# A change to a kernel

A Trainium2 kernel in raw Bass. Each change is traced through the code before it is run; then its result is given, and at the end why.

## The inputs

From the reference program:

~~~python
D_MODEL = 1024
BATCH = 1
SEQ = 256
DEPTH = 1
DEC_BATCH = 8
DEC_SEQ = 8
PAST_LEN = 2048
PAGE_SIZE = 128
N_META = 16
HEAD_DIM = 64
A_WIDTH = D_MODEL // 2
A_HEADS = A_WIDTH // HEAD_DIM
B_WIDTH = D_MODEL // 2
B_HEADS = B_WIDTH // HEAD_DIM
W_LORA = 64
A_LORA = 64
G_LORA = 128
A_PROJ = 3 * A_WIDTH + W_LORA + A_LORA + G_LORA
B_PROJ = 3 * B_WIDTH + B_HEADS
P_TOTAL = A_PROJ + B_PROJ + 2 * D_MODEL
N_GROUPS = 4
EXP_PER_GROUP = 8
N_EXPERTS = N_GROUPS * EXP_PER_GROUP
TOP_K_IN_GROUP = 2
EXPERT_FF = D_MODEL // 4
Q_BLOCK = 128
RMS_EPS = 1e-6
GN_EPS = 64e-5
NEG_INF = -1e30
kernel_name = 'rwkv7_fox_gated_hier_moe_step'
~~~

The reference program's inputs, by name, type and shape:

~~~text
x_prompt: float32 [1, 256, 1024]
x_sample: float32 [8, 8, 1024]
cache_k: float32 [1, 160, 128, 8, 64]
cache_v: float32 [1, 160, 128, 8, 64]
cache_logf: float32 [1, 160, 128, 8]
state_rwkv: float32 [1, 8, 8, 64, 64]
state_shift: float32 [1, 8, 1792]
page_table: int32 [8, 16]
meta_tokens: float32 [16, 1024]
ln1_w: float32 [1, 1024]
w_in: float32 [1, 1024, 5384]
rwkv_mu: float32 [1, 1792]
rwkv_w0: float32 [1, 512]
rwkv_w2: float32 [1, 64, 512]
rwkv_a0: float32 [1, 512]
rwkv_a2: float32 [1, 64, 512]
rwkv_g2: float32 [1, 128, 512]
rwkv_k_k: float32 [1, 512]
rwkv_k_a: float32 [1, 512]
rwkv_r_k: float32 [1, 8, 64]
rwkv_lnx_w: float32 [1, 512]
rwkv_lnx_b: float32 [1, 512]
fox_q_norm: float32 [1, 64]
fox_k_norm: float32 [1, 64]
fox_f_bias: float32 [1, 8]
proj_a: float32 [1, 512, 1024]
proj_b: float32 [1, 512, 1024]
w_out: float32 [1, 1024, 1024]
ln2_w: float32 [1, 1024]
router_grp: float32 [1, 1024, 4]
router_exp: float32 [1, 1024, 32]
exp_w1: float32 [1, 32, 1024, 256]
exp_w3: float32 [1, 32, 1024, 256]
exp_w2: float32 [1, 32, 256, 1024]
ln_f: float32 [1024]
~~~

## The kernel

This version passes the check below. Parts that the changes do not touch are left out, as marked.

~~~python
import math
import concourse.bass as bass
from concourse import mybir
from contextlib import ExitStack
DM, SEQ, NMETA, HD = 1024, 256, 16, 64
DB, DS = 8, 8
PAGE, NPAGES = 128, 16
AW = BW = DM // 2
NH = AW // HD
NPAIR = NH // 2
LORA, GL = 64, 128
AP_ = 3 * AW + 2 * LORA + GL
# ... lines 13 to 15 left out
NS = DB * DS
T = LP + NS
P = 128
# ... lines 19 to 28 left out
SLOTS, SLOT = 8, 2048
# ... lines 30 to 62 left out
def build(nc, A, O):
# ... lines 64 to 68 left out
    def S(name):
        if name not in sems:
            sems[name] = nc.alloc_semaphore(name=name)
        return sems[name]
# ... lines 73 to 76 left out
    with ctx:
        NF = 53000
        arena = ctx.enter_context(nc.sbuf_tensor("arena", [P, NF], f32))
        pt_row = ctx.enter_context(nc.sbuf_tensor("pt_row", [1, DB * NPAGES], i32))
        pt_col = ctx.enter_context(nc.sbuf_tensor("pt_col", [P, 1], i32))
        bank = [ctx.enter_context(nc.psum_tensor(f"bank{i}", [P, 512], f32)) for i in range(8)]
        slot = [arena[:, i * SLOT:(i + 1) * SLOT] for i in range(SLOTS)]
        full = [S(f"slot_full{i}") for i in range(SLOTS + 7)]
        keep = Space(arena, SLOTS * SLOT, NF)
# ... lines 86 to 105 left out
        tail = NF - 4 * SLOT
        wslot = slot + [arena[:, base + i * SLOT:base + (i + 1) * SLOT] for i in range(3)]
        wslot += [arena[:, tail + i * SLOT:tail + (i + 1) * SLOT] for i in range(4)]
        assert 3 * SLOT <= ATILES * ZC + NPAIR * T
        ln_row = A["ln_rows"]
# ... lines 111 to 137 left out
        def page_numbers(sp, s, b):
            return [sp.value_load(pt_row[0:1, bass.ds(b * NPAGES + 4 * (s % 4) + n, 1)], min_val=0,
                                  max_val=A["ck"].shape[0] - 1) for n in range(4)]
        def load_pages(sp, s, pages):
            src = A["ck"] if s < 4 else A["cv"]
            for n in range(4):
                sp.dma_start(slot[s][:, n * BW:(n + 1) * BW],
                             src[bass.ds(pages[n], 1)].rearrange("a p n -> (a p) n")).then_inc(full[s], 16)
        def merge_load(n):
            if n >= 12:
                return A["w_out"][n - 12]
            dd, part = divmod(n, 3)
            return A["w_proj"][dd] if part == 2 else A["w_gate"][2 * dd + part]
        def expert_load(sp, q, part, j):
            s = QE * part + j
            sp.dma_start(wslot[s], A["w_exp"][QE * q + j, part]).then_inc(full[s], 16)
        zslots = [(0, 1), (2, 3), (4, 5)]
        aslots = [6, 7, 0, 1, 2, 3, 4]
        with nc.Block("proj") as block:
            @block.sync
            def _(sp):
                sp.dma_start(xt[0:NMETA, 0, :], A["meta"]).then_inc(S("x_in0"), 16)
                sp.dma_start(xt[NMETA:P, 0, :], A["xp"][0:P - NMETA, :]).then_inc(S("x_in0"), 16)
                sp.dma_start(xt[:, 1, :], A["xp"][P - NMETA:2 * P - NMETA, :]).then_inc(S("x_in1"), 16)
                sp.dma_start(xt[0:NMETA, 2, :], A["xp"][2 * P - NMETA:SEQ, :]).then_inc(S("x_in2"), 16)
                sp.dma_start(xt[NMETA:ROWS[2], 2, :], A["xs"]).then_inc(S("x_in2"), 16)
                sp.dma_start(lnb, ln_row[0, :].partition_broadcast(P)).then_inc(S("ln_in"), 16)
                for c, pair in enumerate(zslots):
                    for half, s in enumerate(pair):
                        sp.dma_start(slot[s], A["w_zb"][c, half]).then_inc(full[s], 16)
                for c, s in enumerate(aslots):
                    if s < 6:
                        sp.wait_ge(S("zb_ps"), 3 * (s // 2) + 3)
                    sp.dma_start(slot[s], A["w_za"][c]).then_inc(full[s], 16)
# ... lines 172 to 177 left out
            def _(pool):
# ... lines 179 to 231 left out
                nc.gpsimd.dma_start(A["cn_dram"], cn_tm[NMETA:ROWS[2], :]).then_inc(S("cn_out"), 16)
                pool.wait_ge(S("cn_out"), 16)
                nc.gpsimd.dma_start(cn8, A["cn_dram"].rearrange("(b t) h -> t b h", t=DS)).then_inc(S("cn_in"), 16)
# ... lines 235 to 249 left out
            def _(act):
                ch = Chain(act, S("act_self"))
                act.dma_start(prm_rows[0:NPRM, :], A["prm"]).then_inc(S("prm_in"), 16)
                act.dma_start(wf, A["w_f"]).then_inc(S("wf_in"), 16)
                act.dma_start(shift_tm, A["shift"]).then_inc(S("shift_in"), 16)
                act.dma_start(qkn, A["qkn"].partition_broadcast(P)).then_inc(S("fp_in"), 16)
                act.dma_start(fb, A["fb"].partition_broadcast(P)).then_inc(S("fp_in"), 16)
                act.dma_start(pt_row[:, :], A["pt"]).then_inc(S("pt_in"), 16)
                act.dma_start(pt_col[:, :], A["pt"].rearrange("a n -> n a")).then_inc(S("pt_in"), 16)
# ... lines 259 to 265 left out
                for i, n in enumerate(ROWS):
                    act.wait_ge(S("xT_ps"), 2 * i + 2)
                    nc.scalar.activation(xnT[:, 4:8, i * P:i * P + n],
                                         bank[2 * i + 1][:, :].rearrange("p (k t) -> p k t", k=4)[:, :, 0:n],
                                         ACT.Copy).then_inc(S("xnT_b"), 1)
                for c in range(3):
                    for i, n in enumerate(ROWS):
                        q = 3 * c + i
                        act.wait_ge(S("zb_ps"), q + 1)
                        nc.scalar.activation(zb[0:n, i, c * BW:(c + 1) * BW], bank[q % 6][0:n, :],
                                             ACT.Copy).then_inc(S("zb_sb"), 1)
# ... lines 277 to 288 left out
                for j in range(1, ATILES, 2):
                    act.wait_ge(S("za_ps"), j + 1)
                    b = bank[j % 4]
                    nc.scalar.activation(za[:, j, 1:1 + LP], b[:, 0:LP], ACT.Copy)
                    nc.scalar.activation(za[:, j, 1 + LP:ZC].rearrange("p (b c) -> p b c", b=DB)[:, :, 1:],
                                         b[:, LP:T].rearrange("p (b c) -> p b c", b=DB), ACT.Copy)\
                        .then_inc(S("za_sb_odd"), 1)
                for i, n in enumerate(ROWS):
                    act.wait_ge(S("qkT_ps"), 2 * i + 2)
                    nc.scalar.activation(qkT[:, 4:8, i * P:i * P + n],
                                         bank[4 + (2 * i + 1) % 3][:, :].rearrange("p (k t) -> p k t", k=4)[:, :, 0:n],
                                         ACT.Copy).then_inc(S("qkT_b"), 1)
            @block.tensor
            def _(pe):
# ... lines 303 to 322 left out
                for c, pair in enumerate(zslots):
                    for s in pair:
                        ring.fills[s] += 1
                        pe.wait_ge(full[s], 16 * ring.fills[s])
                    for i, n in enumerate(ROWS):
# ... lines 328 to 330 left out
                        for k in range(KT):
                            w = slot[pair[k // 4]].rearrange("p (k n) -> p k n", k=4)
# ... lines 333 to 343 left out
                for c, s in enumerate(aslots):
                    ring.fills[s] += 1
                    pe.wait_ge(full[s], 16 * ring.fills[s])
                    w = slot[s].rearrange("p (k n) -> p k n", k=KT)
# ... lines 348 to 477 left out
        with nc.Block("fox") as block:
# ... lines 479 to 532 left out
            def _(act):
                with act.Fori(0, NPAIR) as g:
# ... lines 535 to 539 left out
                    for m, (e, i) in enumerate(cases):
                        nq, nk = NQ[i], NK[i]
                        act.wait_ge(S("fpt_ps"), g * C + m + 1)
                        if i < 2:
                            nc.scalar.activation(fpt[:, m, 0:i + 1, :], bank[6 + m % 2][:, 0:(i + 1) * P]
                                                 .rearrange("p (t q) -> p t q", q=P), ACT.Copy)\
                                .then_inc(S("fpt_sb"), 1)
                        else:
                            nc.scalar.activation(fpt[:, m, 0:2, 0:nq], bank[6 + m % 2][:, 0:2 * P]
                                                 .rearrange("p (t q) -> p t q", q=P)[:, :, 0:nq], ACT.Copy)
                            nc.scalar.activation(fpt[0:NMETA, m, 2, 0:nq], bank[6 + m % 2][0:NMETA, 2 * P:2 * P + nq],
                                                 ACT.Copy).then_inc(S("fpt_sb"), 1)
# ... lines 552 to 597 left out
        with nc.Block("rwkv_pre") as block:
            @block.sync
            def _(sp):
                sp.dma_start(lora, A["lora"]).then_inc(S("lora_in"), 16)
# ... lines 602 to 635 left out
            def _(act):
# ... lines 637 to 649 left out
                for g in range(NPAIR):
                    act.wait_ge(S("g_ps"), g + 1)
                    nc.scalar.activation(gate[:, g, :], bank[g][:, 0:T], ACT.Copy).then_inc(S("gate_sb"), 1)
# ... lines 653 to 746 left out
        with nc.Block("rwkv_pairs") as block:
            @block.sync
            def _(sp):
                sview = A["state"].rearrange("b (g h) v k -> g b v h k", h=2)
# ... lines 751 to 933 left out
            def _(act):
                with act.Fori(0, NPAIR) as g:
                    act.wait_ge(S("alT_ps"), g + 1)
                    nc.scalar.activation(rr[:, :, 0].rearrange("p j h k -> p j (h k)"), b3(0), ACT.Copy, scale=-1.0)\
                        .then_inc(S("al_sb"), 1)
                    act.wait_ge(S("vT_ps"), g + 1)
                    nc.scalar.activation(vtm, b3(1), ACT.Copy).then_inc(S("vtm_sb"), 1)
                    act.wait_ge(S("beT_ps"), g + 1)
                    nc.scalar.activation(betm, b3(0), ACT.Copy).then_inc(S("betm_sb"), 1)
                    act.wait_ge(S("keT_ps"), g + 1)
                    nc.scalar.activation(ketm, b3(1), ACT.Copy).then_inc(S("betm_sb"), 1)
                    act.wait_ge(S("bv_ps"), g + 1)
                    nc.scalar.activation(rr[:, :, 1], bank[2][:, 0:NT * P].rearrange("p (j h v) -> p j h v", j=NT, h=2),
                                         ACT.Copy, scale=-1.0).then_inc(S("bv_sb"), 1)
                    act.wait_ge(S("rw_free"), g + 1)
                    for n, (mt, m) in enumerate(((x2t, x2), (x1t, x1), (x2t, None))):
                        for h in range(2):
# ... lines 951 to 953 left out
                            nc.scalar.activation(mt[:, h], b3(6 + h), ACT.Copy).then_inc(S("sqt_sb"), 1)
                        if m is not None:
                            for h in range(2):
                                act.wait_ge(S("sq_ps"), g * 4 + 2 * n + h + 1)
                                nc.scalar.activation(m[:, h], b3(h), ACT.Copy).then_inc(S("sq_sb"), 1)
                    act.wait_ge(S("st_ps"), g + 2)
                    for h in range(2):
                        r = slice(h * HD, (h + 1) * HD)
                        nc.scalar.activation(s0bd[r, :, r], bank[0][r, :].rearrange("p (b v) -> p b v", b=DB), ACT.Copy)\
                            .then_inc(S("s0_sb"), 1)
                    act.wait_ge(S("wt_ps"), g + 1)
                    nc.scalar.activation(wt, b3(1), ACT.Copy).then_inc(S("wt_sb"), 1)
                    act.wait_ge(S("ox_ps"), g + 1)
                    nc.scalar.activation(otmp, bank[4][:, 0:T], ACT.Copy).then_inc(S("ox_sb"), 1)
                    for i, (lo, hi) in enumerate(((0, 4), (4, 8), (8, 9))):
                        act.wait_ge(S("so_ps"), g * 3 + i + 1)
                        nc.scalar.activation(sout[:, lo:hi, :], bank[5 + i][0:HD, 0:(hi - lo) * P]
                                             .rearrange("p (i t) -> p i t", t=P), ACT.Copy).then_inc(S("so_sb"), 1)
# ... lines 972 to 1014 left out
                    for c in range(NCH):
                        j, r, s = c // 8, slice(32 * (c % 8 // 2), 32 * (c % 8 // 2) + 32), c % 2
                        dve.wait_ge(S("u_ps"), g * NCH + c + 1)
                        nc.vector.scalar_tensor_tensor(out=um2[r, j, s, :], in0=bank[c % 2][r, 0:P],
                                                       scalar=cm2[r, s:s + 1], in1=xm2[r, j, s, :],
                                                       op0=mult, op1=add).then_inc(S("um_ready"), 1)
                        dve.wait_ge(S("s_ps"), g * NCH + c + 1)
                        for h in range(2):
                            d = slice(h * HD, (h + 1) * HD)
                            st = nc.vector.scalar_tensor_tensor(out=sbd[d, (c + 1) % 2, d], in0=sbd[d, c % 2, d],
                                                                scalar=ppend[d, c:c + 1], in1=bank[2 + c % 2][d, d],
                                                                op0=mult, op1=add)
                        st.then_inc(S("s_ready"), 1)
                    dve.wait_ge(S("us_ready"), g * 2 + 2)
                    ch(nc.vector.tensor_reduce(ut, us.rearrange("p b v -> p v b"), AX.X, add))
                    dve.wait_ge(S("uu_raw"), g + 1)
                    nc.vector.tensor_tensor(uu[:, 2, :], uu[:, 2, :], ut, add).then_inc(S("uu_ready"), 1)
                    dve.wait_ge(S("s_ready"), g * NCH + NCH)
                    for h in range(2):
                        d = slice(h * HD, (h + 1) * HD)
                        ch(nc.vector.tensor_copy(snew[d, 0, :], sbd[d, NCH % 2, d]))
                        ch(nc.vector.tensor_tensor(snew[d, 1:, :], s0bd[d, :, d], bc(ppend[d, NCH:], 2, HD), mult))
                        for q in range(2):
                            dve.wait_ge(S("sn_ps"), g * 2 + q + 1)
                            v = snew[d, 1 + 4 * q:5 + 4 * q, :]
                            ch(nc.vector.tensor_tensor(v, v, bank[6 + q][d, :].rearrange("p (b v) -> p b v", b=4)[:, :, d],
                                                       add))
                    dve.sem_inc(S("snew_ready"), 1)
                    dve.wait_ge(S("ocd_ps"), g + 1)
                    dve.wait_ge(S("ox_sb"), g + 1)
                    for j, n in enumerate(ROWS):
                        c = slice(j * P, j * P + n)
                        o = nc.vector.tensor_tensor(ar[:, AL, bass.ds(g, 1), c].rearrange("p a t -> p (a t)"),
                                                    bank[j][:, 0:n], otmp[:, c], add)
                        if j < NT - 1:
                            ch(o)
                    ch(o)
                    dve.sem_inc(S("o_ready"), 1)
                    assert ch.n == per, ch.n
        retire()
        low = Space(arena, base, base + ATILES * ZC)
        oo = low(NPAIR, T)
        osq = low(NPAIR, T)
        oT = lambda g: ar[:, AL, g, 0:T]
        with nc.Block("rwkv_post") as block:
            @block.tensor
            def _(pe):
                for g in range(NPAIR):
                    nc.tensor.matmul(bank[g][:, 0:T], headones, oT(g), start=True, stop=True)\
                        .then_inc(S("om_ps"), 1)
                for g in range(NPAIR):
                    pe.wait_ge(S("osq_ready"), g + 1)
                    nc.tensor.matmul(bank[4 + g][:, 0:T], headones, osq[:, g, :], start=True, stop=True)\
                        .then_inc(S("ov_ps"), 1)
            @block.scalar
            def _(act):
                for g in range(NPAIR):
                    act.wait_ge(S("oc_ready"), g + 1)
                    nc.scalar.activation(osq[:, g, :], oo[:, g, :], ACT.Square).then_inc(S("osq_ready"), 1)
                act.wait_ge(S("ov_ready"), 1)
                nc.scalar.activation(osq, osq, ACT.Sqrt).then_inc(S("ort_ready"), 1)
            @block.vector
            def _(dve):
                ch = Chain(dve, S("post_dve"))
                for g in range(NPAIR):
                    dve.wait_ge(S("om_ps"), g + 1)
                    nc.vector.scalar_tensor_tensor(out=oo[:, g, :], in0=bank[g][:, 0:T], scalar=-1.0 / HD, in1=oT(g),
                                                   op0=mult, op1=add).then_inc(S("oc_ready"), 1)
                dve.wait_ge(S("oc_ready"), 4)
                for g in range(NPAIR):
                    dve.wait_ge(S("ov_ps"), g + 1)
                    ch(nc.vector.tensor_scalar(osq[:, g, :], bank[4 + g][:, 0:T], 1.0 / HD, GN_EPS, mult, add))
                dve.sem_inc(S("ov_ready"), 1)
                dve.wait_ge(S("ort_ready"), 1)
                ch(nc.vector.reciprocal(f4(osq), f4(osq)))
                ch(nc.vector.tensor_tensor(oo, oo, osq, mult))
                for g in range(NPAIR):
                    ch(nc.vector.tensor_scalar(oo[:, g, :], oo[:, g, :], prm[:, LNW + g:LNW + g + 1],
                                               prm[:, LNB + g:LNB + g + 1], mult, add))
                ch(nc.vector.tensor_tensor(oo, oo, bonus, add))
# ... lines 1095 to 1128 stand in the diff
            return s[:, n * BW:(n + 1) * BW]
        with nc.Block("cache") as block:
            @block.sync
            def _(sp):
                sp.dma_start(vnew[:, 0, :], A_vs[0]).then_inc(S("vnew_in0"), 16)
                for b in range(1, DB):
# ... lines 1135 to 1152 stand in the diff
                ch = Chain(pool, S("cache_pool"))
                nc.gpsimd.indirect_dma_start(lfg, None, A["clf"], bass.IndirectOffsetOnAxis(ap=pt_col[:, 0:1], axis=0))\
                    .then_inc(S("lfg_in"), 16)
                ch(nc.gpsimd.memset(tri_key, 1.0))
                ch(nc.gpsimd.affine_select(out=tri_key, in_=tri_key, compare_op=ALU.is_gt, fill=0.0, base=0,
                                           pattern=[[-1, P]], channel_multiplier=1))
                ch(nc.gpsimd.memset(rsuf[:, DB * NPAGES * NH:], 0.0))
                pool.sem_inc(S("tri_ready"), 1)
                ch(nc.gpsimd.memset(qs, 0.0))
                pool.sem_inc(S("qs_zero"), 1)
                ch(nc.gpsimd.memset(hsel, 0.0))
                ch(nc.gpsimd.tensor_tensor(hs8, ident[:, 0:NH], ident[:, 32:32 + NH], add))
                for i in (2, 3):
                    ch(nc.gpsimd.tensor_tensor(hs8, hs8, ident[:, 32 * i:32 * i + NH], add))
# ... lines 1167 to 1178 stand in the diff
                lv = lfg.rearrange("p (k h) -> p k h", h=NH)
                for h in range(NH):
                    mm = nc.tensor.transpose(bank[h // 4][:, (h % 4) * P:(h % 4 + 1) * P], lv[:, :, h], ident)
                    if h % 4 == 3:
                        mm.then_inc(S("lfT_ps"), 1)
                for s in range(4):
                    for i in range(4):
                        mm = nc.tensor.matmul(bank[4 + s][32 * i:32 * i + 32, :], ident[:, 32 * s:32 * s + 32],
                                              q_all.rearrange("p b g c -> p (b g c)"), start=True, stop=True)
                    mm.then_inc(S("qs_ps"), 1)
                pe.wait_ge(S("tri_ready"), 1)
                pe.wait_ge(S("later_ready"), 1)
                for q in range(2):
                    nc.tensor.matmul(bank[2 + q][:, :], tri_key, lfT[:, 4 * q:4 * q + 4, :].rearrange("p h n -> p (h n)"),
                                     start=True, stop=False)
                    nc.tensor.matmul(bank[2 + q][:, :], ones, later[:, 4 * q:4 * q + 4, :].rearrange("p h n -> p (h n)"),
                                     start=False, stop=True).then_inc(S("rsuf_ps"), 1)
                def scores(b):
                    if b == 0:
                        pe.wait_ge(S("rsuf_sb"), 2)
                        pe.wait_ge(S("qs_sb"), 4)
                        pe.wait_ge(S("hsel_ready"), 1)
                    pe.wait_ge(S("kT_done"), 4 * b + 4)
                    for t in range(4):
                        e, d2 = divmod(t, 2)
                        for g in range(NPAIR):
# ... lines 1205 to 1211 stand in the diff
                        for i in range(4):
                            r = slice(32 * i, 32 * i + NH)
                            mm = nc.tensor.matmul(bank[i][32 * g:32 * g + 32, :], hsel[r, g, :], rsT[r, b % 2, :],
                                                  start=False, stop=True)
                    mm.then_inc(S("sco_ps"), 1)
                    if b:
                        pe.wait_ge(S("pn_sb"), b)
                    else:
                        pe.wait_ge(S("o_zero"), 1)
                    for g in range(NPAIR):
                        nc.tensor.matmul(bank[4][32 * g:32 * g + 2 * DS, 0:DS], q_all[:, b, g, :],
                                         knT[:, g, b * DS:(b + 1) * DS], start=True, stop=False)
                    for g in range(NPAIR):
                        mm = nc.tensor.matmul(bank[4][32 * g:32 * g + 2 * DS, 0:DS],
                                              newmask[:, b, 2 * g:2 * g + 2, :].rearrange("p h q -> p (h q)"),
                                              ident[0:DS, 0:DS], start=False, stop=True)
                    mm.then_inc(S("scn_ps"), 1)
                def turn_probs(b):
                    pe.wait_ge(S("exp_done"), 5 * b + 5)
                    for n in range(NPAGES):
                        mm = nc.tensor.matmul(bank[5 + n // 8][:, (n % 8) * NH * DS:(n % 8 + 1) * NH * DS],
                                              pp[:, n, :], valid,
                                              start=True, stop=True)
                        if n % 8 == 7:
                            mm.then_inc(S("pT_ps"), 1)
                    nc.tensor.matmul(bank[4][0:DS, 64:64 + NH * DS], pn, valid, start=True, stop=True)\
                        .then_inc(S("pn_ps"), 1)
# ... lines 1239 to 1251 stand in the diff
                    pe.wait_ge(S("pn_sb"), b + 1)
                    pe.wait_ge(S(f"vnew_in{b % 2}"), 16 * (b // 2 + 1))
                    for g in range(NPAIR):
                        mm = nc.tensor.matmul(bank[7][32 * g:32 * g + 2 * DS, 0:P], pTn[:, 2 * DS * g:2 * DS * (g + 1)],
                                              vnew[:, b % 2, g * P:(g + 1) * P], start=False, stop=True)
                    mm.then_inc(S("att_ps"), 1)
                def turn_out(b):
                    pe.wait_ge(S("o_sb"), b + 1)
                    if b:
                        pe.wait_ge(S("ob_out"), b)
                    nc.tensor.matmul(bank[7][:, P:P + NH * DS], osb, valid, start=True, stop=True)\
                        .then_inc(S("oT_ps"), 1)
                scores(0)
                for b in range(DB):
                    turn_probs(b)
                    if b < DB - 1:
                        scores(b + 1)
                    weigh(b)
                    turn_out(b)
            @block.scalar
            def _(act):
                for q in range(2):
                    act.wait_ge(S("lfT_ps"), q + 1)
                    nc.scalar.activation(lfT[:, 4 * q:4 * q + 4, :], bank[q][:, :].rearrange("p (h n) -> p h n", h=4),
                                         ACT.Copy).then_inc(S("lfT_sb"), 1)
                act.wait_ge(S("qs_zero"), 1)
                for s in range(4):
                    act.wait_ge(S("qs_ps"), s + 1)
                    nc.scalar.activation(qs.rearrange("p b (g s) c -> p b g s c", s=4)[:, :, :, s, 0:2 * DS],
                                         bank[4 + s][:, :].rearrange("p (b g c) -> p b g c", b=DB, g=NPAIR),
                                         ACT.Copy).then_inc(S("qs_sb"), 1)
                rv = rsuf[:, 0:DB * NPAGES * NH].rearrange("p (n h) -> p h n", h=NH)
                for q in range(2):
                    act.wait_ge(S("rsuf_ps"), q + 1)
                    nc.scalar.activation(rv[:, 4 * q:4 * q + 4, :], bank[2 + q][:, :].rearrange("p (h n) -> p h n", h=4),
                                         ACT.Copy).then_inc(S("rsuf_sb"), 1)
                for b in range(DB):
# ... lines 1289 to 1311 stand in the diff
                    nc.vector.transpose(rsT[:, b % 2, :].rearrange("p (n k) -> p n k", k=32), src)\
                        .then_inc(S("rsT_done"), 1)
                for m in (0, 1):
                    turn_keys(0, m)
                lt = later.rearrange("p h (b n) -> p (h b) n", n=NPAGES)
                lf_ = lfT.rearrange("p h (b n) -> p (h b) n", n=NPAGES)
                ch(nc.vector.memset(lt[:, :, NPAGES - 1], 0.0))
                dve.wait_ge(S("lfT_sb"), 2)
                for n in range(NPAGES - 2, -1, -1):
                    ch(nc.vector.tensor_tensor(lt[:, :, n], lt[:, :, n + 1], lf_[:, :, n + 1], add))
                dve.sem_inc(S("later_ready"), 1)
                for m in (2, 3):
                    turn_keys(0, m)
                dve.wait_ge(S("qs_sb"), 4)
                ch(nc.vector.memset(bank[4][:, 0:DS], 0.0))
                ch(nc.vector.memset(bank[7][:, 0:P], 0.0))
                dve.sem_inc(S("o_zero"), 1)
                dve.wait_ge(S("rsuf_sb"), 2)
                dve.wait_ge(S("tri_ready"), 1)
                turn_bias(0)
                def scale_out(b):
                    dve.wait_ge(S("att_ps"), b + 1)
                    nc.vector.tensor_scalar(osb, bank[7][:, 0:P], rs[:, b % 2:b % 2 + 1], None, mult)\
                        .then_inc(S("o_sb"), 1)
                def keep_out(b):
                    dve.wait_ge(S("oT_ps"), b + 1)
                    for e in range(2):
                        r = slice(e * HD, (e + 1) * HD)
                        o = nc.vector.tensor_copy(obT[r, :, LP + b * DS:LP + (b + 1) * DS],
                                                  bank[7][r, P:P + NH * DS].rearrange("p (g e q) -> p g e q",
                                                                                      g=NPAIR, e=2)[:, :, e, :])
                        if e == 0:
                            ch(o)
# ... lines 1345 to 1350 stand in the diff
                        ch(nc.vector.tensor_reduce(mx[:, i:i + 1], bank[i][:, :] if i < 4 else bank[4][:, 0:DS],
# ... lines 1352 to 1375 stand in the diff
                keep_out(DB - 1)
        retire()
        sp6 = Space(arena, base + ATILES * ZC + NPAIR * T, NF)
        h2 = sp6(NT, DM)
        mark6 = sp6.at
        mT = sp6(KT, T)
        xt6 = sp6(NT, DM)
        sga, sgb, tga, tgb = (sp6(2, T) for _ in range(4))
        mfills = cache_fills
        ND = DM // P
        WO = 12
        with nc.Block("merge") as block:
            @block.sync
            def _(sp):
                sp.dma_start(xt6[0:NMETA, 0, :], A["meta"]).then_inc(S("xr_in"), 16)
                sp.dma_start(xt6[NMETA:P, 0, :], A["xp"][0:P - NMETA, :]).then_inc(S("xr_in"), 16)
                sp.dma_start(xt6[:, 1, :], A["xp"][P - NMETA:2 * P - NMETA, :]).then_inc(S("xr_in"), 16)
                sp.dma_start(xt6[0:NMETA, 2, :], A["xp"][2 * P - NMETA:SEQ, :]).then_inc(S("xr_in"), 16)
                sp.dma_start(xt6[NMETA:ROWS[2], 2, :], A["xs"]).then_inc(S("xr_in"), 16)
                for n in range(SLOTS, WO + 4):
                    dd, part = divmod(n - SLOTS, 3)
                    sp.wait_ge(S("mg_ps"), 8 * dd + (2, 6, 8)[part])
                    sp.dma_start(slot[n % SLOTS], merge_load(n)).then_inc(full[n % SLOTS], 16)
                for j in range(QE):
                    dd, part = divmod(SLOTS + j, 3)
                    sp.wait_ge(S("mg_ps"), 8 * dd + (2, 6, 8)[part])
                    expert_load(sp, 0, 0, j)
            @block.tensor
            def _(pe):
                def have(n):
                    pe.wait_ge(full[n % SLOTS], mfills[n % SLOTS] + 16 * (n // SLOTS + 1))
                for d in range(ND):
                    b0 = 4 * (d % 2)
                    n = 3 * (d // 2) + d % 2
                    have(n)
                    if d >= 2:
                        pe.wait_ge(S("sgm_sb"), 2 * (d - 2) + 2)
                        pe.wait_ge(S("tg_sb"), 2 * (d - 2) + 2)
                    w = slot[n % SLOTS].rearrange("p (k a n) -> p k a n", k=KT, a=2)
                    for a in range(2):
                        for k in range(KT):
                            mm = nc.tensor.matmul(bank[b0 + a][:, 0:T], w[:, k, a, :], xnT[:, k, :],
                                                  start=(k == 0), stop=(k == KT - 1))
                        mm.then_inc(S("mg_ps"), 1)
                    n = 3 * (d // 2) + 2
                    have(n)
                    w = slot[n % SLOTS].rearrange("p (d a k n) -> p d a k n", d=2, a=2, k=4)
                    for a, src in enumerate((gate, obT)):
                        for k in range(4):
                            mm = nc.tensor.matmul(bank[b0 + 2 + a][:, 0:T], w[:, d % 2, a, k, :], src[:, k, :],
                                                  start=(k == 0), stop=(k == 3))
                        mm.then_inc(S("mg_ps"), 1)
                pe.wait_ge(S("m_ready"), ND)
                for k in range(KT):
                    n = WO + k // 2
                    if k % 2 == 0:
                        have(n)
                    w = slot[n % SLOTS].rearrange("p (k n) -> p k n", k=2)
                    for i, r in enumerate(ROWS):
                        for half in range(2):
                            mm = nc.tensor.matmul(bank[2 * i + half][0:r, :], mT[:, k, i * P:i * P + r],
                                                  w[:, k % 2, half * 512:(half + 1) * 512],
                                                  start=(k == 0), stop=(k == KT - 1))
                            if k == KT - 1:
                                mm.then_inc(S("ho_ps"), 1)
            @block.scalar
            def _(act):
                for d in range(ND):
                    b0 = 4 * (d % 2)
                    if d >= 2:
                        act.wait_ge(S("tg_sb"), 2 * (d - 2) + 2)
                    for a, sgx in enumerate((sga, sgb)):
                        act.wait_ge(S("mg_ps"), 4 * d + a + 1)
                        nc.scalar.activation(sgx[:, d % 2, :], bank[b0 + a][:, 0:T], ACT.Sigmoid)\
                            .then_inc(S("sgm_sb"), 1)
            @block.gpsimd
            def _(pool):
                for d in range(ND):
                    pool.wait_ge(S("tg_sb"), 2 * d + 2)
                    nc.gpsimd.tensor_tensor(mT[:, d, :], tga[:, d % 2, :], tgb[:, d % 2, :], add)\
# ... lines 1456 to 1497 left out
        with nc.Block("route") as block:
            @block.sync
            def _(sp):
                sp.dma_start(lnb2, ln_row[1, :].partition_broadcast(P)).then_inc(S("ln2_in"), 16)
                sp.dma_start(wr, A["w_r"]).then_inc(S("wr_in"), 16)
# ... lines 1503 to 1519 left out
            def _(act):
# ... lines 1521 to 1526 left out
                for i, n in enumerate(ROWS):
                    act.wait_ge(S("x2T_ps"), 2 * i + 2)
                    nc.scalar.activation(x2T[:, 4:8, i * P:i * P + n],
                                         bank[2 * i + 1][:, :].rearrange("p (k t) -> p k t", k=4)[:, :, 0:n],
                                         ACT.Copy).then_inc(S("x2T_b"), 1)
# ... lines 1532 to 1666 left out
        ofull = full[12:15]
# ... lines 1668 to 1672 left out
        with nc.Block("moe") as block:
            @block.sync
            def _(sp):
                for q in range(1, NQD):
# ... lines 1677 to 1680 left out
                    if q == OVQ - 1:
                        n_pass = sp.value_load(np_i[0:1, 0:1], min_val=1, max_val=MAXOV)
                        with sp.Fori(0, n_pass) as p:
                            e = sp.value_load(gop_i[0:1, bass.ds(p, 1)], min_val=0, max_val=NE - 1)
                            sp.wait_ge(S("o_free"), p + 1)
                            for part in range(3):
                                sp.dma_start(ow[part], A["w_exp"][bass.ds(e, 1), part]
                                             .rearrange("a p n -> (a p) n")).then_inc(ofull[part], 16)
            @block.tensor
            def _(pe):
# ... lines 1691 to 1704 left out
                def hidden(q):
# ... lines 1706 to 1708 left out
                    for k in range(KT):
                        part = k // 4
                        for j in range(QE):
                            s = QE * part + j
                            if k % 4 == 0:
                                pe.wait_ge(full[s], efills[s] + 16 * (q + 1))
# ... lines 1715 to 1730 left out
                def outputs(q):
# ... lines 1732 to 1740 left out
                    for half in range(2):
                        for f in range(2):
                            for j in range(QE):
                                s = 2 * QE + j
                                if half == 0 and f == 0:
                                    pe.wait_ge(full[s], efills[s] + 16 * (q + 1))
# ... lines 1747 to 1794 left out
                for q in range(NQD):
# ... lines 1796 to 1801 left out
                    if q == OVQ - 1:
                        scatter(q)
                        pe.wait_ge(S("hacc"), 6 * q + 6)
                        n_pass = pe.value_load(np_i[0:1, 0:1], min_val=1, max_val=MAXOV)
# ... lines 1806 to 1810 left out
            def _(act):
                def halves(src, dst, wait, done, v):
                    for half in range(2):
                        act.wait_ge(S(wait), v + half + 1)
                        nc.scalar.activation(dst(half), bank[src + half][:, :], ACT.Copy).then_inc(S(done), 1)
# ... lines 1816 to 1821 left out
                def overflow(p):
                    halves(0, xgh(0), "o_xg_ps", "o_xg_sb", p * 2)
                    act.wait_ge(S("o_gT_ps"), p + 1)
                    nc.scalar.activation(gT, bank[6][:, 0:NT * P].rearrange("p (i t) -> p i t", i=NT), ACT.Copy)\
# ... lines 1826 to 1829 left out
                    nc.scalar.activation(hT.rearrange("p f t -> p (f t)"), bank[3][:, 0:FF], ACT.Copy)\
# ... lines 1831 to 1833 left out
                for q in range(NQD):
# ... lines 1835 to 1843 left out
                    nc.scalar.activation(hT.rearrange("p f t -> p (f t)"), bank[3][:, 0:FF], ACT.Copy)\
# ... lines 1845 to 1849 left out
                    nc.scalar.activation(gT, bank[6][:, 0:NT * P].rearrange("p (i t) -> p i t", i=NT), ACT.Copy)\
                        .then_inc(S("gT_sb"), 1)
                    if q == OVQ - 1:
                        act.wait_ge(S("ys_ps"), 6 * q + 6)
                        n_pass = act.value_load(np_i[0:1, 0:1], min_val=1, max_val=MAXOV)
# ... lines 1855 to 1858 left out
            def _(dve):
# ... lines 1860 to 1906 left out
                for q in range(NQD):
# ... lines 1908 to 1915 left out
                    if q == OVQ - 1:
                        accumulate(q)
                        dve.wait_ge(S("hacc"), 6 * q + 6)
                        n_pass = dve.value_load(np_i[0:1, 0:1], min_val=1, max_val=MAXOV)
# ... lines 1920 to 1957 left out
def kernel(**inputs):
# ... lines 1959 to 1973 left out
    w13 = _np.concatenate([w1, w3], 3).transpose(0, 2, 1, 3).reshape(NE, P, 2, SLOT).transpose(0, 2, 1, 3)
    w2 = x["exp_w2"][0].reshape(NE, 2, P, DM).transpose(0, 2, 1, 3).reshape(NE, 1, P, SLOT)
    rows = [x["rwkv_mu"], x["rwkv_w0"], x["rwkv_a0"], x["rwkv_k_k"], x["rwkv_k_a"], x["rwkv_r_k"],
            x["rwkv_lnx_w"], x["rwkv_lnx_b"]]
    arrays = {
        "xp": x["x_prompt"][0], "xs": x["x_sample"].reshape(NS, DM), "meta": x["meta_tokens"],
        "w_zb": w_zb.reshape(3, 2, P, SLOT), "w_za": w_za.reshape(ATILES // 2, P, SLOT),
        "w_f": w_in[:, AP_ + 3 * BW:g0].reshape(KT, P, NH).transpose(1, 0, 2),
        "w_gate": w_gate.reshape(DM // P, P, SLOT), "w_proj": w_proj.reshape(DM // (2 * P), P, SLOT),
        "w_out": x["w_out"][0].reshape(4, 2, P, DM).transpose(0, 2, 1, 3).reshape(4, P, SLOT),
# ... lines 1984 to 1990 left out
        "pt": x["page_table"].reshape(1, DB * NPAGES),
        "ck": x["cache_k"][0].reshape(-1, PAGE, BW), "cv": x["cache_v"][0].reshape(-1, PAGE, BW),
        "clf": x["cache_logf"][0].reshape(-1, PAGE * NH),
# ... lines 1994 to 2000 left out
    A, O, maps = {}, {}, {}
    for n, a in arrays.items():
        a = _np.ascontiguousarray(a)
        maps["in_" + n] = a
        A[n] = nc.dram_tensor("in_" + n, a.shape, _mybir.dt.from_np(a.dtype), kind="ExternalInput").ap()
    for n, s in outs.items():
        O[n] = nc.dram_tensor("out_" + n, s, _mybir.dt.float32, kind="ExternalOutput").ap()
    A["cn_dram"] = nc.dram_tensor("cn_dram", (NS, NH), _mybir.dt.float32, kind="Internal").ap()
    build(nc, A, O)
# ... lines 2010 to 2017 left out
~~~

## The check

Each version is built for the chip and then run in the instruction-level simulator with its race detector on. The run must end, and the outputs must be finite and agree with the reference within bounds. A version can fail by a data race, a semaphore race, a deadlock, NaN or inf, wrong values, a read of memory that it has not written, or a refusal by the build. The simulator fills memory that was never written with NaN and refuses most reads of bytes that still belong to an earlier tile. The race detector takes semaphore waits and drains, with what follows from them, as order. Queue order serves between TensorE's matmuls and transposes, except in the row-tile case below; on another engine it does not order a compute instruction's write after an earlier compute instruction's read, whatever the distance. It also counts as data races, when nothing orders them, two engines on one PSUM bank and 32-partition quadrant, reads included; two matmuls from different row tiles of one tiling mode into one bank and quadrant; and two Pool instructions in which different Q7 cores both read or both write the same 16 partitions, the cores being counted from each operand's start partition. A wait on an engine's compute instruction covers its earlier compute instructions. Most reads of SBUF or PSUM bytes last written under another tensor's name are refused, padding included.

## Change 1, to the kernel above

~~~diff
--- before.py
+++ after.py
@@ -1095,34 +1095,30 @@
                 ch(nc.vector.tensor_tensor(gate, gate, oo, mult))
         retire()
         sp5 = Space(arena, base + ATILES * ZC + NPAIR * T, NF)
-        lfg = sp5(PAGE * NH)
         rsuf = sp5(DB * NPAGES * NH + 32 - NH)
-        tri_key = sp5(P)
-        kT = sp5(2 * NH, NPAGES * 32)
+        kT = [sp5(2 * NH, NPAGES * 32) for _ in range(2)]
         rsT = sp5(2, NPAGES * 32)
         hsel = sp5(NPAIR, 32)
         hs8 = sp5(NH)
         qs = Space(arena, base, base + ATILES * ZC)(DB, 2 * NH, 32)
         mark_pp = sp5.at
         pp = sp5(NPAGES, PAGE)
+        pT = sp5(NPAGES, NH * DS)
         pre = Space(arena, mark_pp, sp5.at)
         lfT, later = (pre(NH, DB * NPAGES) for _ in range(2))
+        lfg = pre(PAGE * NH)
+        osb = sp5(P)
+        tri_key = osb
         pn = sp5(DS)
-        pT = sp5(NPAGES, NH * DS)
         pTn = sp5(NH * DS, parts=DS)
-        osb = sp5(P)
         vnew = sp5(2, BW, parts=DS)
         mx, nm, sums, rs = (sp5(n) for n in (5, 1, 5, 2))
-        NVX = 3
-        vslot = slot[4:8] + [sp5(SLOT) for _ in range(NVX)]
-        NV = len(vslot)
-        vpool = [S(f"v_full{i}") for i in range(NV)]
+        vpool = [S(f"v_full{m}") for m in range(4)]
         valid = ident.rearrange("p (g c) -> p g c", g=NPAIR)[:, :, 0:2 * DS]
         first_fill = [16 * (1 + (s in aslots)) if s < 6 else 16 for s in range(SLOTS)]
-        kneed = lambda b, s: first_fill[s] + 64 * (b + 1)
-        def vfull(k):
-            return (full[4 + k], first_fill[4 + k] + 64) if k < 4 else (vpool[k % NV], 64 * (k // NV + (k % NV >= 4)))
-        cache_fills = [kneed(DB - 1, s) for s in range(4)] + [vfull(s)[1] for s in range(4)]
+        kneed = lambda b, m: first_fill[m] + 64 * (b + 1)
+        vneed = lambda b, m: (vpool[m], 64 * b) if b else (full[4 + m], first_fill[4 + m] + 64)
+        cache_fills = [kneed(DB - 1, m) for m in range(4)] + [first_fill[4 + m] + 64 for m in range(4)]
         def page_load(eng, dst, src, page, sem):
             eng.dma_start(dst, src[bass.ds(page, 1)].rearrange("a p n -> (a p) n")).then_inc(sem, 16)
         def page_part(s, n):
@@ -1135,18 +1131,17 @@
                     if b >= 2:
                         sp.wait_ge(S("att_ps"), b - 1)
                     sp.dma_start(vnew[:, b % 2, :], A_vs[b]).then_inc(S(f"vnew_in{b % 2}"), 16)
-                    pages = []
                     for m in range(4):
-                        pages += [sp.value_load(pt_row[0:1, b * NPAGES + 4 * m + n:b * NPAGES + 4 * m + n + 1])
-                                  for n in range(4)]
+                        pages = [sp.value_load(pt_row[0:1, b * NPAGES + 4 * m + n:b * NPAGES + 4 * m + n + 1])
+                                 for n in range(4)]
                         sp.wait_ge(S("kT_done"), 4 * (b - 1) + m + 1)
                         for n in range(4):
-                            page_load(sp, page_part(slot[m], n), A["ck"], pages[4 * m + n], full[m])
+                            page_load(sp, page_part(slot[m], n), A["ck"], pages[n], full[m])
                 for n in range(4):
                     sp.wait_ge(S("kT_done"), 4 * (DB - 1) + n + 1)
                     sp.dma_start(slot[n], merge_load(n)).then_inc(full[n], 16)
                 for n in range(4, SLOTS):
-                    sp.wait_ge(S("pv_ps"), max(k for k in range(4 * DB) if k % NV == n - 4) + 1)
+                    sp.wait_ge(S("pv_ps"), 4 * (DB - 1) + n - 3)
                     sp.dma_start(slot[n], merge_load(n)).then_inc(full[n], 16)
             @block.gpsimd
             def _(pool):
@@ -1167,12 +1162,13 @@
                 ch(nc.gpsimd.tensor_copy(hsel[:, :, 0:2 * DS].rearrange("p g (e q) -> p g e q", e=2),
                                          bc(hs8.rearrange("p (g e) -> p g e", e=2), 3, DS)))
                 pool.sem_inc(S("hsel_ready"), 1)
-                for k in range(4, 4 * DB):
-                    pages = [pool.value_load(pt_row[0:1, 4 * k + n:4 * k + n + 1]) for n in range(4)]
-                    if k >= NV:
-                        pool.wait_ge(S("pv_ps"), k - NV + 1)
-                    for n in range(4):
-                        page_load(nc.gpsimd, page_part(vslot[k % NV], n), A["cv"], pages[n], vpool[k % NV])
+                for b in range(1, DB):
+                    for m in range(4):
+                        pages = [pool.value_load(pt_row[0:1, b * NPAGES + 4 * m + n:b * NPAGES + 4 * m + n + 1])
+                                 for n in range(4)]
+                        pool.wait_ge(S("pv_ps"), 4 * (b - 1) + m + 1)
+                        for n in range(4):
+                            page_load(nc.gpsimd, page_part(slot[4 + m], n), A["cv"], pages[n], vpool[m])
             @block.tensor
             def _(pe):
                 pe.wait_ge(S("lfg_in"), 16)
@@ -1205,7 +1201,7 @@
                             j = 4 * g + 2 * e + d2
                             for i in range(4):
                                 r = slice(32 * i, 32 * i + 32)
-                                nc.tensor.matmul(bank[i][32 * g:32 * g + 32, :], qs[r, b, j, :], kT[r, j, :],
+                                nc.tensor.matmul(bank[i][32 * g:32 * g + 32, :], qs[r, b, j, :], kT[b % 2][r, j, :],
                                                  start=(t == 0), stop=False)
                     pe.wait_ge(S("rsT_done"), b + 1)
                     for g in range(NPAIR):
@@ -1239,13 +1235,13 @@
                 def weigh(b):
                     pe.wait_ge(S("pT_sb"), 2 * b + 2)
                     for n in range(NPAGES):
-                        k = 4 * b + n // 4
+                        m = n // 4
                         if n % 4 == 0:
-                            pe.wait_ge(*vfull(k))
+                            pe.wait_ge(*vneed(b, m))
                         for g in range(NPAIR):
                             mm = nc.tensor.matmul(bank[7][32 * g:32 * g + 2 * DS, 0:P],
                                                   pT[:, n, 2 * DS * g:2 * DS * (g + 1)],
-                                                  page_part(vslot[k % NV], n % 4)[:, g * P:(g + 1) * P],
+                                                  page_part(slot[4 + m], n % 4)[:, g * P:(g + 1) * P],
                                                   start=(n == 0), stop=False)
                         if n % 4 == 3:
                             mm.then_inc(S("pv_ps"), 1)
@@ -1289,23 +1285,25 @@
                     act.wait_ge(S("nm_ready"), b + 1)
                     if b:
                         act.wait_ge(S("sums_used"), b)
-                        act.wait_ge(S("pn_ps"), b)
                     for i in range(5):
                         src, dst = ((bank[i][:, :].rearrange("p (n k) -> p n k", k=32), pp[:, :, 32 * i:32 * i + 32])
                                     if i < 4 else (bank[4][:, 0:DS], pn))
                         nc.scalar.activation(dst, src, ACT.Exp, bias=nm[:, 0:1], accum_out=sums[:, i:i + 1])\
                             .then_inc(S("exp_done"), 1)
-                    act.wait_ge(S("pT_ps"), 2 * b + 1)
-                    nc.scalar.activation(pT[:, 0:8, :].rearrange("p n c -> p (n c)"), bank[5][:, :], ACT.Copy)\
-                        .then_inc(S("pT_sb"), 1)
+                    for q in range(2):
+                        act.wait_ge(S("pT_ps"), 2 * b + q + 1)
+                        nc.scalar.activation(pT[:, 8 * q:8 * q + 8, :].rearrange("p n c -> p (n c)"), bank[5 + q][:, :],
+                                             ACT.Copy).then_inc(S("pT_sb"), 1)
+                    act.wait_ge(S("pn_ps"), b + 1)
+                    nc.scalar.activation(pTn, bank[4][0:DS, 64:64 + NH * DS], ACT.Copy).then_inc(S("pn_sb"), 1)
             @block.vector
             def _(dve):
                 ch = Chain(dve, S("cache_dve"))
                 def turn_keys(b, m):
                     dve.wait_ge(full[m], kneed(b, m))
-                    if b and m == 0:
-                        dve.wait_ge(S("sco_ps"), b)
-                    nc.vector.transpose(kT[:, :, 128 * m:128 * m + 128].rearrange("p j (n k) -> p n j k", n=4),
+                    if b >= 2 and m == 0:
+                        dve.wait_ge(S("sco_ps"), b - 1)
+                    nc.vector.transpose(kT[b % 2][:, :, 128 * m:128 * m + 128].rearrange("p j (n k) -> p n j k", n=4),
                                         slot[m].rearrange("p (n j k) -> p n j k", n=4, k=32)).then_inc(S("kT_done"), 1)
                 def turn_bias(b):
                     src = bass.AP(rsuf.tensor, rsuf.offset + b * NPAGES * NH, [rsuf.ap[0], [NH, NPAGES], [1, 32]])
@@ -1345,6 +1343,8 @@
                     ch(o)
                     dve.sem_inc(S("ob_out"), 1)
                 for b in range(DB):
+                    if b < DB - 1:
+                        turn_keys(b + 1, 0)
                     dve.wait_ge(S("sco_ps"), b + 1)
                     dve.wait_ge(S("scn_ps"), b + 1)
                     for i in range(5):
@@ -1352,24 +1352,19 @@
                                                    AX.X, vmax))
                     ch(nc.vector.tensor_reduce(nm, mx, AX.X, vmax))
                     nc.vector.tensor_scalar(nm, nm, -1.0, None, mult).then_inc(S("nm_ready"), 1)
+                    if b < DB - 1:
+                        turn_keys(b + 1, 1)
                     if b:
                         scale_out(b - 1)
-                    if b < DB - 1:
-                        turn_keys(b + 1, 0)
-                        turn_keys(b + 1, 1)
-                    if b:
-                        keep_out(b - 1)
                     dve.wait_ge(S("exp_done"), 5 * b + 5)
                     ch(nc.vector.tensor_reduce(rs[:, b % 2:b % 2 + 1], sums, AX.X, add))
                     dve.sem_inc(S("sums_used"), 1)
                     ch(nc.vector.reciprocal(rs[:, b % 2:b % 2 + 1], rs[:, b % 2:b % 2 + 1]))
-                    dve.wait_ge(S("pT_ps"), 2 * b + 2)
-                    nc.vector.tensor_copy(pT[:, 8:16, :].rearrange("p n c -> p (n c)"), bank[6][:, :])\
-                        .then_inc(S("pT_sb"), 1)
-                    dve.wait_ge(S("pn_ps"), b + 1)
-                    nc.vector.tensor_copy(pTn, bank[4][0:DS, 64:64 + NH * DS]).then_inc(S("pn_sb"), 1)
                     if b < DB - 1:
                         turn_keys(b + 1, 2)
+                    if b:
+                        keep_out(b - 1)
+                    if b < DB - 1:
                         turn_keys(b + 1, 3)
                         turn_bias(b + 1)
                 scale_out(DB - 1)
~~~

### Trace

1. Hunks in order.
 - Allocation: `lfg` moves into `pre`, over the tail of `pp`+`pT`. `tri_key` becomes `osb`. `kT` becomes two buffers. `vslot` and `vfull` go, and V uses `slot[4:8]` with `vneed`.
 - Sync: page numbers are read per m, and the merge loads of slots 4..7 wait on `pv_ps` 29..32.
 - Pool: V loads for b=1..7 into `slot[4+m]`, semaphore `vpool[m]`.
 - PE: `scores` reads `kT[b % 2]`, and `weigh` reads `slot[4 + m]`.
 - ACT: takes both `pT` copies (banks 5, 6) and the `pTn` copy (bank 4). Its early wait on `pn_ps` goes.
 - DVE: the `pT`/`pTn` copies go, and `turn_keys` and `keep_out` move.

2. Space. `pp` is 16*128 = 2048 columns and `pT` is 16*64 = 1024, so `pre` spans 3072. `lfT`, `later` and `lfg` take 1024 each, 3072 in all, which fits exactly. `kT` grows by 16*512 = 8192 columns. Three V slots (6144), `lfg` (1024), `tri_key` (128) and 1024 columns of `pT` sharing are saved or overlaid, so growth is small: `lfg` costs nothing new. The total cannot be formed because `base` is not printed.

3. Is `lfg` overwritten while live? Its bytes are `pT`'s. The PE transposes read it and increment `lfT_ps`; ACT waits `lfT_ps` 1 and 2 before everything else, and writes `pT` only after `pT_ps` >= 1. The indirect DMA that fills it is awaited by PE through `lfg_in` 16. Ordered.

4. `tri_key` as `osb`: Pool writes it and increments `tri_ready`, which PE waits on before the two `tri_key` matmuls. DVE writes `osb` first in `scale_out(0)`, after `att_ps` >= 1, a later PE matmul. A wait on that matmul covers the earlier reads.

5. `kT` reuse. `turn_keys(2, 0)` waits `sco_ps` >= 1, so scores(0) has read `kT[0]`. `turn_keys(4, 0)` waits `sco_ps` >= 3, covering scores(2). `turn_keys(7, 0)` waits 6, covering scores(5). m = 1..3 follow later on DVE behind the same wait. `turn_keys(1, ·)` fills the fresh `kT[1]`. PE reads for batch b wait `kT_done` 4b+4: 4 for b=0, 8 for b=1, 32 for b=7. In DVE order the increments still come as (b+1,0)..(b+1,3).

6. Does the early `turn_keys(b+1, 0)` close a cycle? At b=1 it needs `full[0]` for batch 2. Sync first waits `att_ps` >= 1 (vnew) and `kT_done` >= 5. `att_ps` 1 is weigh(0), which sits behind scores(1) on PE. Scores(1) needs `kT_done` 8, `rsT_done` 2 and `pn_sb` 1. The first two came from DVE iteration 0, the last from ACT iteration 0 after `pT_ps` 2 and `pn_ps` 1, both in turn_probs(0). No need for DVE iteration 1. The same holds at b=6: `att_ps` 6 is weigh(5), behind scores(6), fed by iteration 5. No cycle.

7. V ring. Batch 0 waits `full[4+m]` at first_fill+64. Pool refills `slot[4+m]` for b after `pv_ps` >= 4(b-1)+m+1: for b=1, m=0 that is 1; for b=7, m=3 it is 28. PE waits `vpool[m]` 64b, 64 up to 448, with four page DMAs of 16 each. Each refill waits on the reader of the previous fill, so the counts cannot mix. The merge loads wait `pv_ps` 29..32 for slots 4..7, and `cache_fills` ends at first_fill+64 for them, matching.

8. ACT buffers. `pn` in iteration b is written after ACT waited `pn_ps` b in its previous iteration, so the removed wait is replaced. `pT` for b is rewritten after `pT_ps` 2b+1, behind weigh(b-1) in PE order. `pTn` is rewritten after `pn_ps` b+1, likewise. Bank 4: scores(b+1) waits `pn_sb` b+1 before its bank 4 matmuls, and DVE's read of bank 4 precedes `nm_ready`. `pT_sb` reaches 2b+2 with ACT as its only source. PSUM reads by ACT into SBUF are legal.

9. Which order did the removed DVE increments carry? Previously weigh(b)'s `pe.wait_ge(S("pT_sb"), 2 * b + 2)` included a DVE instruction issued after `keep_out(b - 1)`. That matters for bank 7: `keep_out` reads `bank[7][r, P:P + NH * DS]`, and weigh writes `bank[7][32 * g:32 * g + 2 * DS, 0:P]`, the same bank and the same quadrants at other columns.

10. Middle trip, b=3: keep_out(2) runs on DVE before `turn_keys(4, 3)`. PE runs scores(4) before weigh(3), and it waits `kT_done` 20, which is turn_keys(4,3). That covers keep_out(2). First trip b=0 has no earlier keep_out. So b=0..6 stay ordered by `kT_done`.

11. Last trip, b=7. `if b < DB - 1` suppresses both `turn_keys(8, ·)` on DVE and `scores(8)` on PE. PE goes turn_out(6) (`oT_ps` 7), turn_probs(7) (`exp_done` 40), weigh(7). DVE after `nm_ready` 8: scale_out(6), `exp_done` 40, reduce, `sums_used`, reciprocal, then keep_out(6), which waits `oT_ps` 7 and reads bank 7.
 Weigh(7) waits before its first bank 7 matmul:
 - `pT_sb` 16 from ACT. ACT waited `nm_ready` 8, `sums_used` 7 (DVE iteration 6) and `pT_ps` 15 and 16. All DVE points are before keep_out(6).
 - `vpool[0]` 448: Pool waited `pv_ps` 25, PE only.
 Nothing reaches keep_out(6).

12. Could `ob_out` close it? `pe.wait_ge(S("ob_out"), b)` with b=7 does cover keep_out(6), but it stands in `turn_out(7)`, after weigh(7). And `o_sb` 7, waited in turn_out(6), covers only scale_out(6), which precedes keep_out(6). The reverse order fails as well: keep_out(6) waits `oT_ps` 7, which precedes weigh(7). The pair is unordered both ways.

13. The PSUM page of the Trainium skill says a TensorE write and a VectorE read of one bank and quadrant at once raise `PSUM_COLLISION`, disjoint columns included. The check counts that as a data race.

14. Weighing: buffers, counts and cycles close in the printed lines. The removal of DVE's share of `pT_sb` and `pn_sb` leaves keep_out(6)'s read of bank 7 unordered with weigh(7)'s writes in the last trip. Values would likely stay right, since the columns differ and no deadlock arises, so the forecast is that the race detector reports a PSUM bank conflict on bank 7.

Verdict before the run: it fails with a data race (chance of passing: 6 in 100).

### Result

The version failed with a data race.

~~~text
PsumBankConflict: PSUM bank conflict (core 0): PE WRITE(bank7) and the earlier DVE READ(bank7) both use PSUM bank 7, partitions 0-31, and nothing orders them: the earlier instruction is DVE instruction #745 and engine PE is only synchronized with DVE instructions through #742.
Prior Instruction I-6610 : DVE TensorCopy wait:S[oT_ps]>=7 out=[dt.float32@arena_set+21492:[[53000, 64], [336, 4], [1, 8]]] in=[dt.float32@bank7_set+128:[[512, 64], [16, 4], [1, 8]]]  update:S[cache_dve]++1
Current Instruction I-6071 :  PE Matmult wait:S[v_full0]>=448 out=[dt.float32@bank7_set:[[512, 16], [1, 128]]] in=[dt.float32@arena_set+8192:[[53000, 128], [1, 128]], dt.float32@arena_set+50610:[[53000, 128], [1, 16]]] start_tensor_calc=True stop_tensor_calc=False tile_size=(128, 32) tile_position=(0, 0) 
~~~

## Trying a fix

Step 11 found it: DVE #745, waiting `oT_ps` 7, is `keep_out(6)` reading bank 7; the PE matmul waiting `v_full0` 448 opens `weigh(7)`; PE knows DVE only through #742. `weigh` itself must wait on `ob_out`; step 12's wait comes too late.

~~~diff
--- before.py
+++ after.py
@@ -1235,4 +1235,6 @@
                 def weigh(b):
                     pe.wait_ge(S("pT_sb"), 2 * b + 2)
+                    if b:
+                        pe.wait_ge(S("ob_out"), b)
                     for n in range(NPAGES):
                         m = n // 4
~~~

Before its first bank 7 write, `weigh(7)` now needs `ob_out` 7, incremented after both chained reads of `keep_out(6)`. That function needs only `oT_ps` 7 from `turn_out(6)`, earlier on PE, so no cycle forms. For b=1..6, `kT_done` already implied this order. Increment b+1 follows `oT_ps` b+1, hence follows the wait. No space or count changes. The remaining risk is a second fault behind the first, in this block's final trip or in left-out lines. Chance of passing: 92 in 100.

The patched version passed the check.

The pass confirms that the wait on `ob_out` closes the reported pair and that nothing hidden behind it fails the check; the patched version was not run on a chip. It cures the fault, giving up the overlap of `weigh(7)` with `keep_out(6)`. The wait left in `turn_out` is now redundant. The forecast's "needs only `oT_ps` 7" is false: on DVE `keep_out(6)` also stands behind `exp_done` 40, which likewise precedes `weigh(7)`.

## Why change 1 failed

The check and the PSUM page of the Trainium skill give the rule: two engines on one bank and quadrant need order, even at different columns. Before the change, DVE made the second `pT` copy after `keep_out(b - 1)`, so `pT_sb` carried that order in the last trip too. The page measures `PSUM_COLLISION` and mostly wrong data for such reads on trn2, so a chip is exposed if the two overlap.

The trace in hindsight. The forecast that the change would fail with a bank 7 conflict was right. Steps 9 to 12 decided it.

Step 2 is false where it says that "1024 columns of `pT` sharing are saved or overlaid". `pT` takes 1024 columns in `sp5` before and after; of the tiles in `pre`, `lfg` alone brings a saving of 1024. Savings are 6144 + 1024 + 128 = 7296 against 8192, so growth is 896 columns. The pass of the patched version, which has the same allocations, settles the space doubt under the check.

Step 14's "Values would likely stay right, since the columns differ" does not hold on a chip if the two accesses overlap: the PSUM page reports wrong reads at disjoint columns as well. The pass of the patched version supports steps 3 to 8 under the check.

To carry over. When a copy and its semaphore increment move from one engine to another, list which earlier instructions of the old engine that increment also covered, and trace the final trip, where guards such as `if b < DB - 1` remove the waits that cover them elsewhere.
